# A change to a kernel

A Trainium2 kernel in raw Bass. Each change is traced through the code before it is run; then its result is given, and at the end why.

## The inputs

From the reference program:

~~~python
D_MODEL = 1024
BATCH = 1
SEQ = 512
DEPTH = 1
N_META = 16
D_MIX = D_MODEL
GLA_HEADS = 4
GLA_DK = D_MIX // 4 // GLA_HEADS
GLA_DV = D_MIX // 2 // GLA_HEADS
GLA_RANK = 16
GLA_TAU = 16.0
GLA_CHUNK = 64
GLA_PAD = GLA_CHUNK - N_META
SWA_HEADS = 8
SWA_KV_HEADS = 2
SWA_GROUP = SWA_HEADS // SWA_KV_HEADS
SWA_HD = D_MIX // 2 // SWA_HEADS
SWA_WINDOW = 128
SWA_BLOCK = 128
ROPE_DIM = SWA_HD // 4
ROPE_THETA = 500000.0
D_FF = 4 * D_MODEL
EPS = 1e-5
IN_SIZES = (GLA_HEADS * GLA_DK,
            GLA_HEADS * GLA_DK,
            GLA_HEADS * GLA_DV,
            GLA_HEADS * GLA_DV,
            GLA_RANK,
            SWA_HEADS * SWA_HD,
            SWA_KV_HEADS * SWA_HD,
            SWA_KV_HEADS * SWA_HD)
D_IN = sum(IN_SIZES)
CHUNK = 64
Q_BLOCK = 128
EPS_2 = 1e-6
DA_HEADS = 8
DA_HEAD_DIM = 64
DA_WIDTH = DA_HEADS * 2 * DA_HEAD_DIM
ROPE_THETA_2 = 10000.0
ML_HEADS = 4
ML_WIDTH = D_MODEL
ML_HEAD_DIM = ML_WIDTH // ML_HEADS
CONV_WIDTH = 4
D_FF_2 = 2816
def setup_inputs(seed=0):
    out = dict(first_inputs(seed))
    for name, value in second_inputs(seed + 1).items():
        if name != "x":
            out[name + "_2"] = value
    return out
def setup_inputs(seed=0):
    import zlib
    import numpy as np
    out = dict(_drawn_inputs(seed))
    spreads = {}
    factors = {'norm_mix_w': 2.874,
     'gla_norm_w': 5.855,
     'sinks': 64.0,
     'norm_ff_w': 3.049,
     'lambda_q1_2': 23.524,
     'lambda_k1_2': 64.0,
     'lambda_q2_2': 4.304,
     'lambda_k2_2': 2.802,
     'g_subln_2': 4.623,
     'conv_b_2': 8.0,
     'ml_skip_2': 8.0,
     'g_mlnorm_2': 7.05,
     'g_ff2_2': 3.032}
    for name, (base, spread) in spreads.items():
        noise = np.random.default_rng([zlib.crc32(name.encode()), seed]).standard_normal(out[name].shape)
        drawn = base * np.exp(spread * noise) if base else spread * noise
        out[name] = __import__('jax').numpy.asarray(drawn.astype(out[name].dtype))
    for name, factor in factors.items():
        out[name] = (out[name] * factor).astype(out[name].dtype)
    return out
~~~

## The kernel

This version passes the check below. Parts that the changes do not touch are left out, as marked.

~~~python
from contextlib import ExitStack
import numpy as np
import concourse.bass as bass
from concourse import mybir
F32 = mybir.dt.float32
F32R = mybir.dt.float32r
I32 = mybir.dt.int32
ALU = mybir.AluOpType
ACT = mybir.ActivationFunctionType
AX = mybir.AxisListType
P = 128
T = 512
META = 16
D = 1024
KT = D // P
NB = T // P
NEG = -1.0e30
GH, GDK, GDV, RANK = 4, 64, 128, 16
EPS1 = 1e-5
SH, SKV, SHD = 8, 2, 64
DFF1 = 4096
LEVELS = [64, 32, 16, 8, 4, 2, 1]
PLACED = 3
EPS2 = 1e-6
AH, AHD = 8, 64
MH, MHD = 4, 256
CONV = 4
DFF2 = 2816
LAMBDA_INIT = 0.2
# ... lines 30 to 38 stand in the diff
PAIRED = ["gv", "v"]
SIDE = [("ga", 5 * D + P * j) for j in range(8)] + [("gb", 6 * D + P * j) for j in range(8)] + \
       [("op", 4 * D + P * j) for j in range(8)] + [("xm", 3 * D + P * j) for j in range(8)]
C_IN1 = 0
C_OUT1 = C_IN1 + len(IN1)
C_FF1 = C_OUT1 + KT
G_FF1 = DFF1 // (2 * P)
C_FFA = C_FF1 + 4 * G_FF1
G_FF2 = DFF2 // (2 * P)
C_IN2 = C_FFA + 6 * G_FF2
C_SIDE = C_IN2 + len(IN2)
C_QKV = C_SIDE + len(SIDE)
C_PA = C_QKV + 6
C_PB = C_PA + KT
# ... lines 53 to 59 stand in the diff
    i = np.arange(P)
    out = {"c_ident": np.eye(P, dtype=np.float32)}
    masks = [np.eye(P, dtype=bool)]
    for s in LEVELS:
# ... lines 64 to 94 left out
def build(nc, t, out):
    ctx = ExitStack()
    with ctx:
# ... lines 98 to 101 left out
        bank = [ctx.enter_context(nc.psum_tensor(f"bank{b}", [P, T], F32)) for b in range(8)]
# ... lines 103 to 113 left out
        arena = sb("arena", [P, TILES * T])
        def tl(k, n=1):
            return arena[:, k * T:(k + n) * T]
        def tiles(k, n):
            return tl(k, n).rearrange("p (a t) -> p a t", a=n)
        ident = sb("ident", [P, P])
        ones = sb("ones", [P, P])
# ... lines 121 to 123 left out
        sc = sb("sc", [P, 64])
# ... lines 125 to 131 left out
        def pc(name, k=0):
            return par[:, pcol[name] + k:pcol[name] + k + 1]
# ... lines 134 to 143 left out
        wgu = sb("wgu", [RANK, 256])
# ... lines 145 to 151 left out
        S = {}
        def s(name):
            if name not in S:
                S[name] = sem(name)
            return S[name]
# ... lines 157 to 163 left out
        def cols(w, c0, n=P):
            return w[:, c0:c0 + n].rearrange("(k p) n -> p k n", p=P)
        def source(c):
            if c < C_OUT1:
                name, c0 = IN1[c]
# ... lines 169 to 215 left out
        sq = [tl(36), tl(37)]
# ... lines 217 to 221 left out
        gq, gk = tiles(0, 2), tiles(2, 2)
        gr = tiles(6, 4)
        gv = tl(10, 4).rearrange("p (b v) -> p b v", b=NB)
        sqk = tiles(14, 5)
        sv = tl(19).rearrange("p (b v) -> p b v", b=NB)
        levels = tl(22, 2).bitcast(I32).rearrange("p (l i) -> p l i", l=8)
        window = tl(24)[:, 0:272]
        tabs = sb("tabs", [P, 2, META + T])
        mixo = tiles(27, 8)
        AT = tl(31, 4).rearrange("p (c h i) -> p c h i", c=NB, h=GH)
        DE = [tiles(35, 2), tiles(41, 2)]
        QL, KL = [tiles(37, 2), tiles(26, 2)], [tiles(39, 2), tiles(28, 2)]
        kdT = tl(35, 2).rearrange("p (c k) -> p c k", c=NB)
        on = [tl(41), tl(42)]
        state = tl(0, 4).rearrange("p (c j v) -> p c j v", c=NB, j=2)
        gg = sb("gg", [P, 2, META + T])
        msc = tl(20)
        mk = msc[:, 0:32].rearrange("p (j t) -> p j t", j=2)
        mvT = msc[:, 32:96].rearrange("p (j t) -> p j t", j=4)
        skm = msc[:, 96:112]
        svmT = msc[:, 112:128]
        skmrot = msc[:, 128:144]
        kdm = msc[:, 144:176].rearrange("p (j t) -> p j t", j=2)
        e1m = msc[:, 176:208].rearrange("p (j t) -> p j t", j=2)
        kdmT = msc[0:META, 208:464]
        decay = msc[:, 464:472].rearrange("p (j c) -> p j c", j=2)
        vm = tl(21)[0:META, :]
        svm = tl(24)[0:META, 272:400]
        lrT = sb("lrT", [RANK, META + T])
        T1 = tiles(4, 2)
        rot = tiles(26, 5)
        SW = [tl(k, 5)[:, 0:2176].rearrange("p (u k) -> p u k", u=8) for k in (0, 35)]
        PT = tl(5, 6).rearrange("p (u q) -> p u q", u=6)
# ... lines 255 to 262 left out
        ssg, rsg = small[:, 40:56], small[:, 56:72]
# ... lines 264 to 266 left out
        A, B, E = tiles(0, 8), tiles(8, 8), tiles(32, 8)
# ... lines 268 to 279 left out
        after = sb("after", [P, P])
# ... lines 281 to 310 left out
        def _(sp):
# ... lines 312 to 314 left out
            def load(c):
# ... lines 316 to 318 left out
                for src, at in parts:
                    dst = stage[:, c % STAGES, :].rearrange("p (k n) -> p k n", k=src.shape[1] if at is None else KT)
                    if at is not None:
                        dst = dst[at[0], at[1], :] if C_OUT1 <= c < C_FF1 else dst[:, :, at[0]:at[1]]
                    sp.dma_start(dst, src).then_inc(landed[c % STAGES], 16)
            def load_ffn(c0, i, static, steps):
                for j, src in enumerate(steps):
                    c = c0 + j
                    sp.wait_ge(chunk_lo, c - STAGES + 1)
                    dst = stage[:, (static + j) % STAGES, :]
                    if src.shape[-1] == P:
                        dst = dst.rearrange("p (k n) -> p k n", k=KT)
# ... lines 331 to 374 left out
        def _(act):
# ... lines 376 to 398 left out
            def square(k, kt):
                act.wait_ge(H_added, norm_H[k] + kt + 1)
                dst = sq[kt % 2]
                if k in SUMMED:
                    if kt == 0:
                        dst = sq_sum
# ... lines 405 to 413 left out
            def norm(k, first=0):
# ... lines 415 to 421 left out
                if k == 2:
                    act.wait_ge(s("var23"), 1)
                    A_(std, std, ACT.Sqrt).then_inc(s("std_ready"), 1)
                    A_(std2, bank[7][:, :], ACT.Sqrt, scale=1.0 / D, bias=e).then_inc(s("std_ready"), 1)
                    k = 3
                else:
                    A_(std, bank[7][:, :], ACT.Sqrt, scale=1.0 / D, bias=e).then_inc(s("std_ready"), 1)
# ... lines 429 to 439 left out
            A_(std5, ss5, ACT.Sqrt, scale=1.0 / D, bias=eps[:, 0:1]).then_inc(s("std_ready"), 1)
            hi(0)
            for kt in range(5, KT):
                act.wait_ge(s("xt_done"), kt + 1)
                A_(H[:, kt, :], bank[kt % 4][:, :], ACT.Copy).then_inc(s("start_copied"), 1)
            act.wait_ge(s("xt_out"), PAR_OUT)
            for kt in range(KT):
                act.wait_ge(s("xt_done"), turned_at(kt))
                A_(xhi[:, kt, :], bank[4 + kt % 4][:, :], ACT.Copy, scale=pc("norm_mix_w", kt)).then_inc(s("x_rounded"), 1)
# ... lines 449 to 451 left out
            A_(mhi[:, :, :], um[:, :, :], ACT.Copy).then_inc(s("start_copied"), 1)
            act.wait_ge(s("lam_sums"), 1)
            A_(lam[:, 2:4], lam[:, 0:2], ACT.Exp).then_inc(s("lam_exp"), 1)
            A_(silu_c, par[:, pcol["c_2"]:pcol["c_2"] + KT], ACT.Silu).then_inc(s("silu_c"), 1)
            def level_decay(lv):
# ... lines 457 to 476 stand in the diff
                    A_(dst, pm[0:RANK] if name == "lr" else pm, ACT.Copy)
                if name == "gk":
                    ins = A_(gk[:, j, :], b, ACT.Copy)
                elif name == "lr":
                    ins = A_(lrT[:, META:], b[0:RANK, :], ACT.Copy)
                elif name == "gq":
                    ins = A_(gq[:, j, :], b, ACT.Copy, scale=GDK ** -0.5)
# ... lines 484 to 490 stand in the diff
                    ins = A_(sqk[:, 4, :], b, ACT.Copy)
                elif name == "sv":
                    ins = A_(tl(25), b, ACT.Copy)
                elif name == "sq":
                    ins = A_(sqk[:, j, :], b, ACT.Copy, scale=SHD ** -0.5)
# ... lines 496 to 557 stand in the diff
                m = b % 2
                act.wait_ge(s("sw_nm"), b + 1)
                A_(es[m], es[m], ACT.Exp)
                k0 = P if b == 0 else 0
                for u in range(SH):
                    link(A_(SW[m][:, u, k0:], SW[m][:, u, k0:], ACT.Exp, bias=nm[m][:, u:u + 1], accum_out=rs[m][:, u:u + 1]))
                A_(rs[m], rs[m], ACT.Copy).then_inc(s("sw_exp"), 1)
            sw_exp(0)
            sw_exp(1)
            for b in range(NB):
                if b:
                    act.wait_ge(s("sw_o"), b)
                for n, (g, kb) in enumerate(turns(b)):
                    act.wait_ge(s("sw_pt"), turned[b] + n + 1)
                    src, dst = bank[4 + (turned[b] + n) % 2], PT[:, 3 * g + kb, :]
# ... lines 573 to 579 left out
            act.wait_ge(s("gla_mix"), NB)
# ... lines 581 to 587 left out
            def ffn1_group(g, chunk, last=False):
                hi(*chunk(0))
                for j in range(2):
# ... lines 591 to 593 left out
                    A_(hidhi[:, j, :], act_t[j], ACT.Square).then_inc(hid_rounded, 1)
# ... lines 595 to 633 left out
            def rot_dma(bt):
                src = (A, B)[bt // 2][:, 4 * (bt % 2):4 * (bt % 2) + 4, :]
# ... lines 636 to 676 left out
            def group_out(g):
                b, hh = divmod(g, 2)
                act.wait_ge(s("oat_done"), g + 1)
                A_(A[:, 4 * hh:4 * hh + 4, b * P:(b + 1) * P], bank[7][:, :].rearrange("p (h q) -> p h q", h=4), ACT.Copy,
                   scale=sc[:, 63:64]).then_inc(s("ya_out"), 1)
# ... lines 682 to 821 left out
        def _(pe):
            mm = nc.tensor.matmul
# ... lines 824 to 852 left out
            def project_pair(c, outs):
                wait_split(c + 1)
                for b in range(NB):
                    for kt in range(KT):
                        hi2, lo2 = (x[:, c % SPLITS:c % SPLITS + 2, kt * P:(kt + 1) * P] for x in (whi, wlo))
                        ins = three(outs[b // 2][:, (b % 2) * 2 * P:(b % 2 + 1) * 2 * P], xhi[:, kt, b * P:(b + 1) * P],
                                    xlo[:, kt, b * P:(b + 1) * P], hi2, lo2, kt == 0, kt == KT - 1)
                return ins
            def norm(k, free):
                for semaphore, value in free:
                    pe.wait_ge(semaphore, value)
                if k in SUMMED:
                    pe.wait_ge(s("sq_summed"), 5 * SUMMED[k] + 5)
                    mm(bank[7][:, :], ones[:, :], sq_sum, start=True, stop=False).then_inc(s("sq_used"), 1)
                    if k == 2:
                        pe.wait_ge(s("sqg_summed"), 5)
                        mm(bank[6][:, :], ones[:, :], sqg_sum, start=True, stop=False).then_inc(s("sqg_used"), 1)
                    for m in range(2):
                        pe.wait_ge(s("sq_ready"), 8 * IDX[k] + 7 + m)
                        mm(bank[7][:, :], ones[:, :], sq[m], start=False, stop=(m == 1)).then_inc(s("sq_used"), 1)
                        if k == 2:
                            pe.wait_ge(s("sqg_ready"), 7 + m)
                            mm(bank[6][:, :], ones[:, :], sqg[m], start=False, stop=(m == 1)).then_inc(s("sqg_used"), 1)
# ... lines 876 to 886 left out
            nc.tensor.transpose(bank[7][:, 124:196], tl(11)[0:72, 0:P], ident[0:72, 0:72]).then_inc(s("xt_done"), 1)
# ... lines 888 to 896 left out
            for kt in range(KT):
                ins = nc.tensor.transpose(bank[3][:, kt * META:(kt + 1) * META], mnorm[:, kt * P:(kt + 1) * P], ident[0:META, 0:META])
            ins.then_inc(s("xt_done"), 1)
            def project_turning(c, out):
                wait_split(c)
                for kt in range(KT):
                    pe.wait_ge(x_ready, kt + 1)
                    if kt + 4 < KT:
# ... lines 905 to 998 stand in the diff
                    if i >= 4:
                        pe.wait_ge(s("sw_sd"), i - 3)
                    r0, out = 64 * (h // 4), bank[2 * (h // 4) + h % 2]
# ... lines 1002 to 1009 stand in the diff
                if b == 0:
                    pe.wait_ge(s("gla_mix"), NB)
                for n, (g, kb) in enumerate(turns(b)):
# ... lines 1013 to 1015 left out
                    out, k0, rows = bank[4 + i % 2], (0, P + META, P)[kb], (P, P, META)[kb]
# ... lines 1017 to 1036 left out
            def ffn_group(g, base, per, hb, hid0, first, filling=None, static=None, before_down=None):
                n1 = per - 2
                c0, st = (g * per + base), static
                if first:
                    project_two(c0, [bank[0][:, :], bank[1][:, :]], filling, 2 if n1 == 2 else 0)
                for j in range(2 if first else 0, n1):
                    if not first:
                        pe.wait_ge(H_added, g * 8 + (hb - 8 + 4 + j + 1))
                    project(c0 + j, bank[j][:, :], static=st + j).then_inc(chunk_done, 1)
# ... lines 1046 to 1160 left out
            for k in range(6):
# ... lines 1162 to 1164 left out
                for q in range(4):
# ... lines 1166 to 1168 left out
                    for kt in range(2):
                        if k % 4 == 0 or m == 0 or m == 2:
                            pe.wait_ge(x_ready, 8 * (5 if m < 2 else 6) + 2 * head + kt + 1)
                        col = (2 * (q // 2) + kt) * MHD + e * P
# ... lines 1173 to 1279 left out
        def _(dve):
            V = nc.vector
            link = Link(dve, s("dve_link"))
            def lo(c, static=None):
                static = c if static is None else static
                if isinstance(c, int):
                    if c >= CHUNKS:
                        return
                    dve.wait_ge(chunk_hi, c + 1)
                else:
                    i, per, base = c
                    dve.wait_ge(chunk_hi, i * per + (base + 1))
                V.tensor_tensor(wlo[:, static % SPLITS, :], stage[:, static % STAGES, :],
                                whi[:, static % SPLITS, :].bitcast(F32), ALU.subtract).then_inc(chunk_lo, 1)
# ... lines 1294 to 1358 left out
            dve.wait_ge(s("const_loaded"), 16 * 13)
# ... lines 1360 to 1363 left out
            V.tensor_copy(junk[:, 0:1], sc[:, 1:2]).then_inc(s("lam_sums"), 1)
# ... lines 1365 to 1371 left out
            V.tensor_copy(sc[:, 60:61], sc[:, 1:2]).then_inc(s("rot_zero"), 1)
            def rotate(x, r, cos, sin):
                link(V.tensor_tensor(x, x, cos, ALU.mult))
                link(V.tensor_tensor(r, r, sin, ALU.mult))
                return V.tensor_tensor(x, x, r, ALU.add)
            bx = gg[:, :, META:]
# ... lines 1378 to 1380 left out
            def diff(lv):
                n = LEVELS[lv]
                if lv >= 2:
                    dve.wait_ge(s("ql_ready"), lv - 1)
                first, second = halves(bx, n)
                d1, d2 = halves(DE[lv % 2], n)
                r = first[:, :, :, n - 1:n].to_broadcast([P, 2, T // (2 * n), n])
                V.tensor_tensor(d1, r, first, ALU.subtract)
                V.tensor_tensor(d2, second, r, ALU.subtract).then_inc(s("diff_ready"), 1)
            def scale(lv):
                dve.wait_ge(s("decay_ready"), lv + 1)
                if lv >= 2:
                    dve.wait_ge(s("lv_done"), lv)
                n = LEVELS[lv]
# ... lines 1395 to 1425 stand in the diff
                dve.wait_ge(s("lv_done"), n + 1)
# ... lines 1427 to 1487 stand in the diff
                    dve.wait_ge(s("sw_pt"), turned[b - 1])
                for n, h in enumerate(HEADS):
                    dve.wait_ge(s("sw_s"), b * SH + n + 1)
                    V.tensor_tensor_reduce(SW[m][:, h, k0:], bank[2 * (h // 4) + h % 2][:, k0:272], window[:, k0:], 1.0,
                                           sinks[:, h:h + 1], ALU.add, ALU.max, mx[m][:, h:h + 1]).then_inc(s("sw_sd"), 1)
                dve.wait_ge(s("sw_sd"), SH * (b + 1))
                link(V.tensor_scalar(nm[m], mx[m], -1.0, None, ALU.mult))
                V.tensor_tensor(es[m], sinks[:, :], nm[m], ALU.add).then_inc(s("sw_nm"), 1)
# ... lines 1496 to 1502 stand in the diff
                rd, k0 = rden[b % 2], P if b == 0 else 0
                link(V.tensor_tensor(rd, rs[b % 2], es[b % 2], ALU.add))
                link(V.reciprocal(rd, rd))
                p = SW[b % 2][:, :, k0:]
                V.tensor_tensor(p, p, rd.unsqueeze(2).to_broadcast([P, SH, 272 - k0]), ALU.mult).then_inc(s("sw_p"), 1)
# ... lines 1508 to 1512 left out
            def sum_square(k, kt):
# ... lines 1514 to 1517 left out
                V.tensor_tensor(sq_sum, sq_sum, sq[kt % 2], ALU.add).then_inc(s("sq_summed"), 1)
# ... lines 1519 to 1932 left out
~~~

## The check

Each version is built for the chip and then run in the instruction-level simulator with its race detector on. The run must end, and the outputs must be finite and agree with the reference within bounds. A version can fail by a data race, a semaphore race, a deadlock, NaN or inf, wrong values, a read of memory that it has not written, or a refusal by the build. The simulator fills memory that was never written with NaN and refuses most reads of bytes that still belong to an earlier tile.

## Change 1, to the kernel above

~~~diff
--- before.py
+++ after.py
@@ -30,9 +30,12 @@
 FFN_RES = 0.5
 STAGES, SPLITS, AHEAD = 3, 4, 3
 SQ0 = 1552
-IN1 = ([("gk", 256 + P * j) for j in range(2)] + [("lr", 1536), ("gq", 0)]
-       + [("gv", 512 + P * j) for j in range(4)] + [("gq", P), ("sk", 2064), ("sv", 2192)]
-       + [("sq", SQ0 + 64 * j) for j in range(4)] + [("gr", 1024 + P * j) for j in range(4)])
+IN1 = ([("lr", 1536)] + [("gk", 256 + P * j) for j in range(2)] + [("gq", P * j) for j in range(2)] + [("sk", 2064), ("sv", 2192)]
+       + [("sq", SQ0 + 64 * j) for j in range(4)] + [("gr", 1024)] + [("gv", 512 + P * j) for j in range(4)]
+       + [("gr", 1024 + P * j) for j in range(1, 4)])
+SV_TURN = 8
+def in1_slot(c):
+    return c + (c > SV_TURN)
 WITH_META = ["gk", "lr", "gv", "sk", "sv"]
 IN2 = ([("q", P * j) for j in range(8)] + [("k", D + P * j) for j in range(7)] + [("v", 2 * D + P * j) for j in range(8)]
        + [("k", D + P * 7)])
@@ -53,7 +56,7 @@
 C_OUT2 = C_PB + KT
 C_FFB = C_OUT2 + KT
 CHUNKS = C_FFB + 6 * G_FF2
-assert (C_IN1 + 4) % 2 == 0 and (C_IN2 + 15) % 2 == 0 and SPLITS % 2 == 0
+assert (C_IN1 + 12) % 2 == 0 and (C_IN2 + 15) % 2 == 0 and SPLITS % 2 == 0
 PARAMS = ["norm_mix_w", "norm_ff_w", "final_norm_w", "g_ff1_2", "g_mix_2", "g_ff2_2", "g_final_2", "conv_b_2",
           "conv_w_2", "ml_skip_2", "g_mlnorm_2", "c_2", "b_gate", "gla_norm_w", "g_subln_2", "b_ada_2"]
 def shape_constants():
@@ -457,20 +460,84 @@
                 act.wait_ge(s("diff_ready"), lv + 1)
                 d = DE[lv % 2]
                 A_(d, d, ACT.Exp, scale=1 / 16.0).then_inc(s("decay_ready"), 1)
+            def place(n):
+                w = LEVELS[n - 1]
+                act.wait_ge(s("selected"), n)
+                act.wait_ge(s("lv_done"), n + 1)
+                for k0 in range(0, P, 2 * w):
+                    for par_ in range(2):
+                        for cp in range(2):
+                            src = bank[4 + 2 * par_ + cp][:, :].rearrange("p (c h i) -> p c h i", c=2, h=2)
+                            ins = A_(AT[k0:k0 + w, 2 * cp:2 * cp + 2, par_::2, k0 + w:k0 + 2 * w],
+                                     src[k0:k0 + w, :, :, k0 + w:k0 + 2 * w], ACT.Copy)
+                ins.then_inc(s("selected"), 1)
+            def soft_gate():
+                act.wait_ge(s("z_ready"), 1)
+                for j in range(2):
+                    A_(T1[:, j, :], bank[5 + j][:, :], ACT.Abs, bias=pc("b_gate", j))
+                    link(A_(e1m[:, j, :], bank[7][:, j * META:(j + 1) * META], ACT.Abs, bias=pc("b_gate", j)))
+                A_(T1, T1, ACT.Exp, scale=-1.0)
+                link(A_(e1m, e1m, ACT.Exp, scale=-1.0))
+                A_(T1, T1, ACT.Ln, bias=1.0)
+                A_(e1m, e1m, ACT.Ln, bias=1.0).then_inc(s("softplus"), 1)
+            def fetch_rotated():
+                act.wait_ge(s("rot_zero"), 1)
+                act.wait_ge(s("in1_out"), in1_slot(10) + 1)
+                act.wait_ge(s("lv_done"), len(LEVELS) + 1)
+                for hb in (0, 64):
+                    for x, y in ((0, 8), (8, 0)):
+                        act.dma_start(rot[hb + x:hb + x + 8, :, :], sqk[hb + y:hb + y + 8, :, :]).then_inc(s("rot_in"), 16)
+                        act.dma_start(skmrot[hb + x:hb + x + 8, :], skm[hb + y:hb + y + 8, :]).then_inc(s("rot_in"), 16)
+            def key_decays():
+                act.wait_ge(s("kdiff_ready"), 1)
+                A_(DE[1], DE[1], ACT.Exp, scale=1 / 16.0)
+                act.wait_ge(s("ql_ready"), len(LEVELS))
+                A_(DE[0], gg[:, :, META:], ACT.Exp, scale=1 / 16.0)
+                A_(e1m, e1m, ACT.Exp, scale=1 / 16.0)
+                A_(decay, gg[:, :, META + P - 1::P], ACT.Exp, scale=1 / 16.0).then_inc(s("kdecay_ready"), 1)
+            def take_turned():
+                act.wait_ge(s("kt_done"), 1)
+                for q in range(2):
+                    A_(kdT[:, 2 * q:2 * q + 2, :], bank[4 + q][:, :].rearrange("p (c k) -> p c k", c=2), ACT.Copy)
+                A_(kdmT, bank[6][0:META, 0:256], ACT.Copy)
+                A_(svm, bank[6][0:META, 256:384], ACT.Copy)
+                A_(vm, bank[7][0:META, :], ACT.Copy).then_inc(s("kt_out"), 1)
+            def out_squares():
+                for c in range(NB):
+                    act.wait_ge(s("o_done"), c + 1)
+                    for h in range(GH):
+                        link(A_(tl(35)[:, 0:P], bank[4 + c][:, h * P:(h + 1) * P], ACT.Square,
+                                accum_out=ssg[:, c * GH + h:c * GH + h + 1]))
+                A_(tl(35)[:, 0:1], ssg[:, 0:1], ACT.Copy).then_inc(s("oss"), 1)
             nmeta = 0
             for c, (name, c0) in enumerate(IN1):
                 hi(c + AHEAD)
+                if c == 12:
+                    key_decays()
+                if c == 14:
+                    fetch_rotated()
                 if name in PAIRED and c % 2 == 0:
                     continue
+                if c == 5:
+                    level_decay(1)
+                if 7 <= c <= 11:
+                    level_decay(c - 5)
+                if 7 <= c < 7 + PLACED:
+                    place(c - 6)
+                if c == 16:
+                    take_turned()
+                if c == 18:
+                    out_squares()
                 act.wait_ge(chunk_done, c + 1)
-                b = bank[c % 4][:, :]
+                sl = in1_slot(c)
+                b = bank[sl % 3][:, :]
                 j = sum(1 for x in IN1[:c] if x[0] == name)
                 if name == "gv":
                     for jj in (j - 1, j):
-                        A_(mvT[:, jj, :], bank[4][:, nmeta * META:(nmeta + 1) * META], ACT.Copy)
+                        A_(mvT[:, jj, :], bank[3][:, nmeta * META:(nmeta + 1) * META], ACT.Copy)
                         nmeta += 1
                 elif name in WITH_META:
-                    pm = bank[4][:, nmeta * META:(nmeta + 1) * META]
+                    pm = bank[3][:, nmeta * META:(nmeta + 1) * META]
                     nmeta += 1
                     dst = {"gk": lambda: mk[:, j, :], "lr": lambda: lrT[:, 0:META],
                            "sk": lambda: skm, "sv": lambda: svmT}[name]()
@@ -484,7 +551,7 @@
                 elif name == "gv":
                     for x in range(2):
                         ins = A_(gv[:, 2 * x:2 * x + 2, (j - 1) * P:(j + 1) * P],
-                                 bank[(c - 1 + x) % 4][:, :].rearrange("p (b v) -> p b v", b=2), ACT.Copy)
+                                 bank[(sl - 1 + x) % 3][:, :].rearrange("p (b v) -> p b v", b=2), ACT.Copy)
                         if x == 0:
                             ins.then_inc(s("in1_out"), 1)
                 elif name == "sk":
@@ -496,62 +563,14 @@
                 elif name == "gr":
                     ins = A_(gr[:, j, :], b, ACT.Silu)
                 ins.then_inc(s("in1_out"), 1)
-                if name == "sq" and j == 2:
+                if c == SV_TURN:
                     act.wait_ge(s("sv_t"), 1)
-                    A_(sv, bank[5][:, :].rearrange("p (b v) -> p b v", b=NB), ACT.Copy).then_inc(s("sv_out"), 1)
-                if name == "gr" and j == 1:
+                    A_(sv, bank[(sl + 1) % 3][:, :].rearrange("p (b v) -> p b v", b=NB), ACT.Copy).then_inc(s("in1_out"), 1)
+                if c == 1:
+                    soft_gate()
+                if c == 4:
                     level_decay(0)
-                if name == "gr" and j == 0:
-                    act.wait_ge(s("rot_zero"), 1)
-                    act.wait_ge(s("in1_out"), c + 1)
-                    for hb in (0, 64):
-                        for x, y in ((0, 8), (8, 0)):
-                            act.dma_start(rot[hb + x:hb + x + 8, :, :], sqk[hb + y:hb + y + 8, :, :]).then_inc(s("rot_in"), 16)
-                            act.dma_start(skmrot[hb + x:hb + x + 8, :], skm[hb + y:hb + y + 8, :]).then_inc(s("rot_in"), 16)
-                if c == 7:
-                    act.wait_ge(s("z_ready"), 1)
-                    for j in range(2):
-                        A_(T1[:, j, :], bank[5 + j][:, :], ACT.Abs, bias=pc("b_gate", j))
-                        link(A_(e1m[:, j, :], bank[7][:, j * META:(j + 1) * META], ACT.Abs, bias=pc("b_gate", j)))
-                    A_(T1, T1, ACT.Exp, scale=-1.0)
-                    link(A_(e1m, e1m, ACT.Exp, scale=-1.0))
-                    A_(T1, T1, ACT.Ln, bias=1.0)
-                    A_(e1m, e1m, ACT.Ln, bias=1.0).then_inc(s("softplus"), 1)
-            def place(n):
-                w = LEVELS[n - 1]
-                act.wait_ge(s("selected"), n)
-                act.wait_ge(s("lv_done"), n + 1)
-                for k0 in range(0, P, 2 * w):
-                    for par_ in range(2):
-                        for cp in range(2):
-                            src = bank[4 * (n % 2) + 2 * par_ + cp][:, :].rearrange("p (c h i) -> p c h i", c=2, h=2)
-                            ins = A_(AT[k0:k0 + w, 2 * cp:2 * cp + 2, par_::2, k0 + w:k0 + 2 * w],
-                                     src[k0:k0 + w, :, :, k0 + w:k0 + 2 * w], ACT.Copy)
-                ins.then_inc(s("selected"), 1)
-            for lv in range(1, len(LEVELS)):
-                level_decay(lv)
-                if 2 <= lv <= PLACED + 1:
-                    place(lv - 1)
-            act.wait_ge(s("kdiff_ready"), 1)
-            A_(DE[1], DE[1], ACT.Exp, scale=1 / 16.0)
-            act.wait_ge(s("ql_ready"), len(LEVELS))
-            A_(DE[0], gg[:, :, META:], ACT.Exp, scale=1 / 16.0)
-            A_(e1m, e1m, ACT.Exp, scale=1 / 16.0)
-            A_(decay, gg[:, :, META + P - 1::P], ACT.Exp, scale=1 / 16.0).then_inc(s("kdecay_ready"), 1)
-            act.wait_ge(s("kt_done"), 1)
-            act.wait_ge(s("kd_made"), 1)
-            for q in range(2):
-                A_(kdT[:, 2 * q:2 * q + 2, :], bank[q][:, :].rearrange("p (c k) -> p c k", c=2), ACT.Copy)
-            A_(kdmT, bank[2][0:META, 0:256], ACT.Copy)
-            A_(svm, bank[2][0:META, 256:384], ACT.Copy)
-            A_(vm, bank[3][0:META, :], ACT.Copy).then_inc(s("kt_out"), 1)
             A_(small[:, 255:256], eps[:, 0:1], ACT.Sqrt)
-            for c in range(NB):
-                act.wait_ge(s("o_done"), c + 1)
-                for h in range(GH):
-                    link(A_(tl(35)[:, 0:P], bank[c][:, h * P:(h + 1) * P], ACT.Square,
-                            accum_out=ssg[:, c * GH + h:c * GH + h + 1]))
-            A_(tl(35)[:, 0:1], ssg[:, 0:1], ACT.Copy).then_inc(s("oss"), 1)
             act.wait_ge(s("ovar"), 1)
             A_(rsg, ssg, ACT.Sqrt).then_inc(s("ostd"), 1)
             def sw_exp(b):
@@ -905,94 +924,99 @@
                         turn_rows(kt + 4)
                     ins = three(out, *w(c, kt), xhi[:, kt, :], xlo[:, kt, :], kt == 0, kt == KT - 1)
                 return ins
+            def gate_low_rank():
+                pe.wait_ge(s("in1_out"), 1)
+                pe.wait_ge(s("const_loaded"), 16 * 13)
+                for j in range(2):
+                    g = wgu[:, j * P:(j + 1) * P]
+                    mm(bank[5 + j][:, :], g, lrT[:, META:], start=True, stop=True)
+                    ins = mm(bank[7][:, j * META:(j + 1) * META], g, lrT[:, 0:META], start=True, stop=True)
+                ins.then_inc(s("z_ready"), 1)
+            def level(n):
+                if n == 0:
+                    q, k = gq, gk
+                    pe.wait_ge(s("in1_out"), 5)
+                    pe.wait_ge(s("g_ready"), 1)
+                else:
+                    q, k = QL[(n - 1) % 2], KL[(n - 1) % 2]
+                    pe.wait_ge(s("ql_ready"), n)
+                    pe.wait_ge(s("selected"), n)
+                for c in range(NB):
+                    for h in range(GH):
+                        r0, j, t0 = 64 * (h % 2), h // 2, c * P
+                        col = ((c % 2) * 2 + j) * P
+                        ins = mm(bank[4 + 2 * (h % 2) + c // 2][:, col:col + P], k[r0:r0 + 64, j, t0:t0 + P],
+                                 q[r0:r0 + 64, j, t0:t0 + P], start=True, stop=True)
+                ins.then_inc(s("lv_done"), 1)
+            def turn_keys():
+                pe.wait_ge(s("kd_made"), 1)
+                pe.wait_ge(s("selected"), 8)
+                for c in range(NB):
+                    for j in range(2):
+                        nc.tensor.transpose(bank[4 + c // 2][:, (c % 2) * 256 + j * P:(c % 2) * 256 + (j + 1) * P],
+                                            DE[1][:, j, c * P:(c + 1) * P], ident[:, :])
+                for j in range(2):
+                    nc.tensor.transpose(bank[6][0:META, j * P:(j + 1) * P], kdm[:, j, :], ident[:, :])
+                nc.tensor.transpose(bank[6][0:META, 256:384], svmT, ident[:, :])
+                pe.wait_ge(s("in1_out"), in1_slot(15) + 1)
+                for j in range(4):
+                    ins = nc.tensor.transpose(bank[7][0:META, j * P:(j + 1) * P], mvT[:, j, :], ident[:, :])
+                ins.then_inc(s("kt_done"), 1)
+            def state_parts():
+                pe.wait_ge(s("kt_out"), 1)
+                for n in range(NB):
+                    for j in range(2):
+                        k, v = (kdmT[:, j * P:(j + 1) * P], vm) if n == 0 else (kdT[:, n - 1, j * P:(j + 1) * P], gv[:, n - 1, :])
+                        ins = mm(bank[4 + n][:, j * 256:(j + 1) * 256], k, v[:, j * 256:(j + 1) * 256], start=True, stop=True)
+                ins.then_inc(s("st_done"), 1)
+            def linear_out():
+                pe.wait_ge(s("st_ready"), 1)
+                for c in range(NB):
+                    for j in range(2):
+                        mm(bank[4 + c][:, j * 256:(j + 1) * 256], T1[:, j, c * P:(c + 1) * P], state[:, c, j, :],
+                           start=(j == 0), stop=False, skip_group_check=True)
+                    for h in range(GH):
+                        ins = mm(bank[4 + c][:, h * P:(h + 1) * P], AT[:, c, h, :], gv[:, c, h * P:(h + 1) * P],
+                                 start=False, stop=(h == GH - 1), skip_group_check=True)
+                    ins.then_inc(s("o_done"), 1)
             nmeta = 0
             for c, (name, c0) in enumerate(IN1):
-                out = bank[c % 4][:, :]
-                if name in PAIRED and c % 2:
+                sl, paired = in1_slot(c), name in PAIRED
+                out = bank[sl % 3][:, :]
+                if paired and c % 2:
                     continue
-                if c >= 4:
-                    pe.wait_ge(s("in1_out"), c - 3 + (name in PAIRED))
-                if name in PAIRED:
-                    project_pair(c, [bank[c % 4], bank[(c + 1) % 4]])
+                if sl + paired >= 3:
+                    pe.wait_ge(s("in1_out"), sl + paired - 2)
+                if paired:
+                    project_pair(c, [bank[sl % 3], bank[(sl + 1) % 3]])
                 else:
                     ins = project(c, out) if c else project_turning(c, out)
                 if name in WITH_META:
                     if nmeta == 0:
                         pe.wait_ge(s("xm_ready"), 1)
                     else:
-                        pe.wait_ge(s("in1_out"), c)
+                        pe.wait_ge(s("in1_out"), sl)
                     for cc in range(c, c + 1 + (name in PAIRED)):
-                        pm = bank[4][:, nmeta * META:(nmeta + 1) * META]
+                        pm = bank[3][:, nmeta * META:(nmeta + 1) * META]
                         nmeta += 1
                         for kt in range(KT):
                             ins = three(pm, *w(cc, kt), mhi[:, kt, :], mlo[:, kt, :], kt == 0, kt == KT - 1)
                 ins.then_inc(chunk_done, 2 if name in PAIRED else 1)
-                if name == "sq" and c0 == SQ0 + 64:
-                    pe.wait_ge(s("g_ready"), 1)
-                    pe.wait_ge(s("in1_out"), c - 1)
+                if c == SV_TURN:
+                    pe.wait_ge(s("in1_out"), sl - 1)
                     for b in range(NB):
-                        ins = nc.tensor.transpose(bank[5][:, b * P:(b + 1) * P], tl(25)[:, b * P:(b + 1) * P], ident[:, :])
+                        ins = nc.tensor.transpose(bank[(sl + 1) % 3][:, b * P:(b + 1) * P], tl(25)[:, b * P:(b + 1) * P], ident[:, :])
                     ins.then_inc(s("sv_t"), 1)
-                if c == 6:
-                    pe.wait_ge(s("in1_out"), 3)
-                    pe.wait_ge(s("const_loaded"), 16 * 13)
-                    for j in range(2):
-                        g = wgu[:, j * P:(j + 1) * P]
-                        mm(bank[5 + j][:, :], g, lrT[:, META:], start=True, stop=True)
-                        ins = mm(bank[7][:, j * META:(j + 1) * META], g, lrT[:, 0:META], start=True, stop=True)
-                    ins.then_inc(s("z_ready"), 1)
-            def level(n, q, k):
-                for c in range(NB):
-                    for h in range(GH):
-                        r0, j, t0 = 64 * (h % 2), h // 2, c * P
-                        col = ((c % 2) * 2 + j) * P
-                        ins = mm(bank[4 * (n % 2) + 2 * (h % 2) + c // 2][:, col:col + P], k[r0:r0 + 64, j, t0:t0 + P],
-                                 q[r0:r0 + 64, j, t0:t0 + P], start=True, stop=True)
-                ins.then_inc(s("lv_done"), 1)
-            pe.wait_ge(s("in1_out"), len(IN1))
-            pe.wait_ge(s("sv_out"), 1)
-            pe.wait_ge(s("g_ready"), 1)
-            level(0, gq, gk)
-            for lv in range(len(LEVELS)):
-                pe.wait_ge(s("ql_ready"), lv + 1)
-                if lv >= 1:
-                    pe.wait_ge(s("selected"), lv)
-                level(lv + 1, QL[lv % 2], KL[lv % 2])
-            pe.wait_ge(s("kd_made"), 1)
-            pe.wait_ge(s("selected"), 7)
-            for c in range(NB):
-                for j in range(2):
-                    nc.tensor.transpose(bank[c // 2][:, (c % 2) * 256 + j * P:(c % 2) * 256 + (j + 1) * P],
-                                        KL[1][:, j, c * P:(c + 1) * P], ident[:, :])
-            for j in range(2):
-                nc.tensor.transpose(bank[2][0:META, j * P:(j + 1) * P], kdm[:, j, :], ident[:, :])
-            nc.tensor.transpose(bank[2][0:META, 256:384], svmT, ident[:, :])
-            for j in range(4):
-                ins = nc.tensor.transpose(bank[3][0:META, j * P:(j + 1) * P], mvT[:, j, :], ident[:, :])
-            ins.then_inc(s("kt_done"), 1)
-            pe.wait_ge(s("kt_out"), 1)
-            pe.wait_ge(s("selected"), 8)
-            for n in range(NB):
-                for j in range(2):
-                    k, v = (kdmT[:, j * P:(j + 1) * P], vm) if n == 0 else (kdT[:, n - 1, j * P:(j + 1) * P], gv[:, n - 1, :])
-                    ins = mm(bank[4 + n][:, j * 256:(j + 1) * 256], k, v[:, j * 256:(j + 1) * 256], start=True, stop=True)
-            ins.then_inc(s("st_done"), 1)
-            pe.wait_ge(s("st_ready"), 1)
-            for c in range(NB):
-                for j in range(2):
-                    mm(bank[c][:, j * 256:(j + 1) * 256], QL[1][:, j, c * P:(c + 1) * P], state[:, c, j, :],
-                       start=(j == 0), stop=False, skip_group_check=True)
-                for h in range(GH):
-                    ins = mm(bank[c][:, h * P:(h + 1) * P], AT[:, c, h, :], gv[:, c, h * P:(h + 1) * P],
-                             start=False, stop=(h == GH - 1), skip_group_check=True)
-                ins.then_inc(s("o_done"), 1)
-            for c in range(NB):
-                pe.wait_ge(s("on_ready"), c + 1)
-                if c >= 2:
-                    pe.wait_ge(s("gla_mix"), c - 1)
-                for h in range(GH):
-                    ins = nc.tensor.transpose(bank[4 + c % 2][:, h * P:(h + 1) * P], on[c % 2][:, h * P:(h + 1) * P], ident[:, :])
-                ins.then_inc(s("ot_done"), 1)
+                if c == 1:
+                    gate_low_rank()
+                if 5 <= c <= 12:
+                    level(c - 5)
+                if c == 14:
+                    turn_keys()
+                if c == 16:
+                    state_parts()
+                if c == 17:
+                    linear_out()
             def sw_scores(b):
                 for n, h in enumerate(HEADS):
                     i = b * SH + n
@@ -1002,8 +1026,16 @@
                     q = sqk[r0:r0 + 64, h % 4, b * P:(b + 1) * P]
                     k0, at = P if b == 0 else 0, META + (b - 1) * (META + P)
                     mm(out[:, k0:272], q, keys_w[r0:r0 + 64, at + k0:at + 272], start=True, stop=True).then_inc(s("sw_s"), 1)
+            def out_turn(c):
+                pe.wait_ge(s("on_ready"), c + 1)
+                for h in range(GH):
+                    ins = nc.tensor.transpose(bank[4 + c][:, h * P:(h + 1) * P], on[c % 2][:, h * P:(h + 1) * P], ident[:, :])
+                ins.then_inc(s("ot_done"), 1)
             pe.wait_ge(s("rope_done"), 2)
+            pe.wait_ge(s("in1_out"), in1_slot(len(IN1) - 1) + 1)
             sw_scores(0)
+            for c in range(NB):
+                out_turn(c)
             sw_scores(1)
             for b in range(NB):
                 pe.wait_ge(s("sw_p"), b + 1)
@@ -1395,31 +1427,19 @@
                 e1, e2 = halves(DE[lv % 2], n)
                 link(V.tensor_tensor(halves(QL[lv % 2], n)[1], e2, halves(gq, n)[1], ALU.mult))
                 V.tensor_tensor(halves(KL[lv % 2], n)[0], e1, halves(gk, n)[0], ALU.mult).then_inc(s("ql_ready"), 1)
-            for c in range(C_IN1, C_OUT1):
-                lo(c + AHEAD)
-                if c == C_OUT1 - 3:
-                    diff(0)
-                if c == C_OUT1 - 1:
-                    dve.wait_ge(s("in1_out"), 9)
-                    scale(0)
-                if c == C_OUT1 - 2:
-                    dve.wait_ge(s("rot_in"), 8 * 16)
-                    link(rotate(skm, skmrot, tabs[:, 0, 0:META], tabs[:, 1, 0:META]))
-                    rotate(sqk, rot, *(tabs[:, i, META:].unsqueeze(1).to_broadcast([P, 5, T]) for i in range(2)))\
-                        .then_inc(s("rope_done"), 1)
-                if c == 7:
-                    dve.wait_ge(s("softplus"), 1)
-                    for j in range(2):
-                        V.tensor_scalar(gg[:, j, META:], bank[5 + j][:, :], pc("b_gate", j), 0.0, ALU.add, ALU.min)
-                        link(V.tensor_scalar(gg[:, j, 0:META], bank[7][:, j * META:(j + 1) * META], pc("b_gate", j), 0.0, ALU.add, ALU.min))
-                    link(V.tensor_tensor(T1, gg[:, :, META:], T1, ALU.subtract))
-                    link(V.tensor_tensor(e1m, gg[:, :, 0:META], e1m, ALU.subtract))
-                    for j in range(2):
-                        for b in range(NB):
-                            V.tensor_tensor_scan(gg[:, j, META + b * P:META + (b + 1) * P], ones[:, :], T1[:, j, b * P:(b + 1) * P],
-                                                 0.0, ALU.mult, ALU.add)
-                        link(V.tensor_tensor_scan(gg[:, j, 0:META], ones[:, 0:META], e1m[:, j, :], 0.0, ALU.mult, ALU.add))
-                    V.tensor_copy(sc[:, 57:58], sc[:, 1:2]).then_inc(s("g_ready"), 1)
+            def gate_sums():
+                dve.wait_ge(s("softplus"), 1)
+                for j in range(2):
+                    V.tensor_scalar(gg[:, j, META:], bank[5 + j][:, :], pc("b_gate", j), 0.0, ALU.add, ALU.min)
+                    link(V.tensor_scalar(gg[:, j, 0:META], bank[7][:, j * META:(j + 1) * META], pc("b_gate", j), 0.0, ALU.add, ALU.min))
+                link(V.tensor_tensor(T1, gg[:, :, META:], T1, ALU.subtract))
+                link(V.tensor_tensor(e1m, gg[:, :, 0:META], e1m, ALU.subtract))
+                for j in range(2):
+                    for b in range(NB):
+                        V.tensor_tensor_scan(gg[:, j, META + b * P:META + (b + 1) * P], ones[:, :], T1[:, j, b * P:(b + 1) * P],
+                                             0.0, ALU.mult, ALU.add)
+                    link(V.tensor_tensor_scan(gg[:, j, 0:META], ones[:, 0:META], e1m[:, j, :], 0.0, ALU.mult, ALU.add))
+                V.tensor_copy(sc[:, 57:58], sc[:, 1:2]).then_inc(s("g_ready"), 1)
             def select(n):
                 if n == PLACED + 1:
                     dve.wait_ge(s("selected"), n)
@@ -1427,61 +1447,83 @@
                 m = levels[:, n, :].unsqueeze(1).unsqueeze(1).to_broadcast([P, 2, 2, P])
                 for par_ in range(2):
                     for cp in range(2):
-                        src = bank[4 * (n % 2) + 2 * par_ + cp][:, :].rearrange("p (c h i) -> p c h i", c=2, h=2)
+                        src = bank[4 + 2 * par_ + cp][:, :].rearrange("p (c h i) -> p c h i", c=2, h=2)
                         link(V.copy_predicated(AT[:, 2 * cp:2 * cp + 2, par_::2, :], m, src))
                 V.tensor_copy(sc[:, 58:59], sc[:, 1:2]).then_inc(s("selected"), 1)
-            for lv in range(len(LEVELS)):
-                if lv + 1 < len(LEVELS):
-                    diff(lv + 1)
-                else:
-                    last = bx.rearrange("p j (c t) -> p j c t", c=NB)
-                    V.tensor_tensor(DE[1].rearrange("p j (c t) -> p j c t", c=NB),
-                                    last[:, :, :, P - 1:P].to_broadcast([P, 2, NB, P]), last, ALU.subtract)
-                    V.tensor_tensor(e1m, gg[:, :, META - 1:META].to_broadcast([P, 2, META]), gg[:, :, 0:META],
-                                    ALU.subtract).then_inc(s("kdiff_ready"), 1)
-                if lv:
-                    scale(lv)
-                if not 1 <= lv <= PLACED:
-                    select(lv)
-            dve.wait_ge(s("kdecay_ready"), 1)
-            dve.wait_ge(s("lv_done"), 7)
-            link(V.tensor_tensor(KL[1], DE[1], gk, ALU.mult))
-            link(V.tensor_tensor(QL[1], DE[0], gq, ALU.mult))
-            V.tensor_tensor(kdm, e1m, mk, ALU.mult).then_inc(s("kd_made"), 1)
-            select(7)
-            link(V.memset(tl(0, 4), 0.0))
-            dve.wait_ge(s("st_done"), 1)
-            for n in range(NB):
-                for j in range(2):
-                    for hh in range(2):
-                        r, c0 = slice(64 * hh, 64 * hh + 64), 128 * hh
-                        src = bank[4 + n][r, j * 256 + c0:j * 256 + c0 + P]
-                        dst = state[r, n, j, c0:c0 + P]
-                        if n == 0:
-                            ins = V.tensor_copy(dst, src)
-                        else:
-                            ins = V.scalar_tensor_tensor(out=dst, in0=state[r, n - 1, j, c0:c0 + P], scalar=decay[r, j, n - 1:n],
-                                                         in1=src, op0=ALU.mult, op1=ALU.add)
-                link(ins)
-            V.tensor_copy(sc[:, 59:60], sc[:, 1:2]).then_inc(s("st_ready"), 1)
-            dve.wait_ge(s("oss"), 1)
-            V.tensor_scalar(ssg, ssg, 1.0 / GDV, EPS1, ALU.mult, ALU.add).then_inc(s("ovar"), 1)
-            dve.wait_ge(s("ostd"), 1)
-            link(V.reciprocal(rsg, rsg))
-            def normalise(c):
-                V.tensor_tensor(on[c % 2].rearrange("p (h v) -> p h v", h=GH), bank[c][:, :].rearrange("p (h v) -> p h v", h=GH),
-                                rsg[:, c * GH:(c + 1) * GH].unsqueeze(2).to_broadcast([P, GH, P]), ALU.mult).then_inc(s("on_ready"), 1)
-            normalise(0)
-            for c in range(NB):
-                if c + 1 < NB:
-                    normalise(c + 1)
-                dve.wait_ge(s("ot_done"), c + 1)
-                V.scalar_tensor_tensor(out=mixo[:, 0:4, c * P:(c + 1) * P], in0=bank[4 + c % 2][:, :].rearrange("p (h i) -> p h i", h=GH),
-                                       scalar=pc("gla_norm_w"), in1=gr[:, :, c * P:(c + 1) * P],
-                                       op0=ALU.mult, op1=ALU.mult).then_inc(s("gla_mix"), 1)
+            def key_diffs():
+                dve.wait_ge(s("ql_ready"), len(LEVELS) - 1)
+                last = bx.rearrange("p j (c t) -> p j c t", c=NB)
+                V.tensor_tensor(DE[1].rearrange("p j (c t) -> p j c t", c=NB),
+                                last[:, :, :, P - 1:P].to_broadcast([P, 2, NB, P]), last, ALU.subtract)
+                V.tensor_tensor(e1m, gg[:, :, META - 1:META].to_broadcast([P, 2, META]), gg[:, :, 0:META],
+                                ALU.subtract).then_inc(s("kdiff_ready"), 1)
+            def decayed_keys():
+                dve.wait_ge(s("kdecay_ready"), 1)
+                dve.wait_ge(s("lv_done"), 7)
+                link(V.tensor_tensor(DE[1], DE[1], gk, ALU.mult))
+                link(V.tensor_tensor(T1, DE[0], gq, ALU.mult))
+                V.tensor_tensor(kdm, e1m, mk, ALU.mult).then_inc(s("kd_made"), 1)
             kw = keys_w.rearrange("p (b t) -> p b t", b=NB)
-            V.tensor_copy(kw[:, :, 0:META], skm.unsqueeze(1).to_broadcast([P, NB, META]))
-            V.tensor_copy(kw[:, :, META:], sqk[:, 4, :].rearrange("p (b t) -> p b t", b=NB)).then_inc(s("rope_done"), 1)
+            def rope():
+                dve.wait_ge(s("rot_in"), 8 * 16)
+                link(rotate(skm, skmrot, tabs[:, 0, 0:META], tabs[:, 1, 0:META]))
+                rotate(sqk, rot, *(tabs[:, i, META:].unsqueeze(1).to_broadcast([P, 5, T]) for i in range(2)))\
+                    .then_inc(s("rope_done"), 1)
+            def window_keys():
+                dve.wait_ge(s("rope_done"), 1)
+                V.tensor_copy(kw[:, :, 0:META], skm.unsqueeze(1).to_broadcast([P, NB, META]))
+                V.tensor_copy(kw[:, :, META:], sqk[:, 4, :].rearrange("p (b t) -> p b t", b=NB)).then_inc(s("rope_done"), 1)
+            def states():
+                link(V.memset(tl(0, 4), 0.0))
+                dve.wait_ge(s("st_done"), 1)
+                for n in range(NB):
+                    for j in range(2):
+                        for hh in range(2):
+                            r, c0 = slice(64 * hh, 64 * hh + 64), 128 * hh
+                            src = bank[4 + n][r, j * 256 + c0:j * 256 + c0 + P]
+                            dst = state[r, n, j, c0:c0 + P]
+                            if n == 0:
+                                ins = V.tensor_copy(dst, src)
+                            else:
+                                ins = V.scalar_tensor_tensor(out=dst, in0=state[r, n - 1, j, c0:c0 + P], scalar=decay[r, j, n - 1:n],
+                                                             in1=src, op0=ALU.mult, op1=ALU.add)
+                    link(ins)
+                V.tensor_copy(sc[:, 59:60], sc[:, 1:2]).then_inc(s("st_ready"), 1)
+            for c in range(C_IN1, C_OUT1):
+                lo(c + AHEAD)
+                if c == 3:
+                    gate_sums()
+                    diff(0)
+                elif c == 4:
+                    diff(1)
+                elif c == 5:
+                    dve.wait_ge(s("in1_out"), 5)
+                    scale(0)
+                elif c == 6:
+                    select(0)
+                    scale(1)
+                    diff(2)
+                elif c in (7, 8, 9):
+                    scale(c - 5)
+                    diff(c - 4)
+                elif c == 10:
+                    select(4)
+                    scale(5)
+                    diff(6)
+                elif c == 11:
+                    select(5)
+                    scale(6)
+                    key_diffs()
+                elif c == 12:
+                    select(6)
+                    decayed_keys()
+                elif c == 14:
+                    select(7)
+                    rope()
+                elif c == 15:
+                    window_keys()
+                elif c == 17:
+                    states()
             def sw_mask(b):
                 k0, m = P if b == 0 else 0, b % 2
                 if b >= 2:
@@ -1496,7 +1538,22 @@
             def sw_mix(b):
                 dve.wait_ge(s("sw_o"), b + 1)
                 V.tensor_copy(mixo[:, 4:8, b * P:(b + 1) * P], bank[6 + b % 2][:, :].rearrange("p (i q) -> p i q", i=4)).then_inc(s("sw_mix"), 1)
+            def normalise(c):
+                V.tensor_tensor(on[c % 2].rearrange("p (h v) -> p h v", h=GH), bank[4 + c][:, :].rearrange("p (h v) -> p h v", h=GH),
+                                rsg[:, c * GH:(c + 1) * GH].unsqueeze(2).to_broadcast([P, GH, P]), ALU.mult).then_inc(s("on_ready"), 1)
+            dve.wait_ge(s("oss"), 1)
+            V.tensor_scalar(ssg, ssg, 1.0 / GDV, EPS1, ALU.mult, ALU.add).then_inc(s("ovar"), 1)
             sw_mask(0)
+            dve.wait_ge(s("ostd"), 1)
+            link(V.reciprocal(rsg, rsg))
+            normalise(0)
+            for c in range(NB):
+                if c + 1 < NB:
+                    normalise(c + 1)
+                dve.wait_ge(s("ot_done"), c + 1)
+                V.scalar_tensor_tensor(out=mixo[:, 0:4, c * P:(c + 1) * P], in0=bank[4 + c][:, :].rearrange("p (h i) -> p h i", h=GH),
+                                       scalar=pc("gla_norm_w"), in1=gr[:, :, c * P:(c + 1) * P],
+                                       op0=ALU.mult, op1=ALU.mult).then_inc(s("gla_mix"), 1)
             sw_mask(1)
             for b in range(NB):
                 dve.wait_ge(s("sw_exp"), b + 1)
~~~

### Trace

**Step 1. The diff, hunk by hunk.**
- `IN1` is reordered: 0 lr; 1-2 gk; 3-4 gq; 5 sk; 6 sv; 7-10 sq; 11 gr; 12-15 gv; 16-18 gr. `in1_slot(c)` adds one after c=8. The assert now covers chunk 12.
- ACT: helpers run inside the chunk loop. Projections use a ring of three banks, meta columns use bank 3, levels use banks 4-7. `sv_out` is folded into `in1_out`.
- PE: gate, levels, key turns, states and linear outputs are interleaved. The decayed query is T1 and the decayed key is DE[1]. `out_turn` goes to bank 4+c.
- DVE: the same work is scheduled by c. Rope moves after the levels, window keys move ahead of the states, and normalising moves after `sw_mask(0)`.

**Step 2. Counts and pairing.** Old and new `IN1` both hold 19 chunks. Pairs start at 12 and 14, so their SPLITS slots are (0,1) and (2,3), adjacent for `project_pair`. The meta projections number 1+2+1+1+4 = 9, or 144 columns of bank 3. Every column start agrees with the input sizes.

**Step 3. Can the three-bank ring be overwritten early?** `in1_out` stands at slot+1 after each chunk, and the sv turn supplies count 10.
- c=0..2 use banks 0..2; c=3 waits for 1.
- c=8 is slot 8, bank 2. The turn uses bank 0 (slot 9) and waits for 7, which covers slot 6 in bank 0 and also the write of `tl(25)` at c=6.
- c=9 is slot 10, bank 1, and waits for 8.
- c=12 is slots 13,14, banks 1,2, and waits for 12, covering slots 10 and 11. ACT at c=13 reads `(sl - 1 + x) % 3` = 1,2.
- c=14 uses banks 0,1 and waits for 14. Slot 13 signals through the x==0 increment.
- c=18 is slot 19, bank 1, and waits for 17.
The ring holds.

**Step 4. Meta in bank 3.** The first use waits for `xm_ready`, which must follow `um`, the product of the earlier bank 3 transposes; the lines that copy them are left out. Later uses wait for `in1_out >= sl`: 1 at c=1, 13 at c=12, 15 at c=14. ACT's previous bank 3 reads are then complete, so no PE/ACT bank collision arises. The softmax scores take bank 3 only after `in1_out` 20.

**Step 5. Is the early gate safe?** `gate_low_rank` at c=1 waits for `in1_out` 1, which is lrT, and for the constants. Banks 5-7 held turned x; c=0 waited for all eight `x_ready`. ACT's `soft_gate` follows its c=1 evacuation, and PE issues the gate after chunk 1, so the two do not wait in a cycle. DVE at c=3 waits for `softplus`; `level(0)` waits for `g_ready` before overwriting banks 5-7. T1 (tiles 4,5) is written earlier than before; the start-phase owners of those tiles are in omitted lines.

**Step 6. First levels.** ACT c=4 `level_decay(0)` needs `diff_ready` 1, from DVE c=3, whose `lo(6)` needs `hi(6)` issued at ACT c=3. ACT c=5 needs `diff_ready` 2 from DVE c=4, where `lo(7)` has `hi(7)` already. DVE c=5 waits for `in1_out` 5 (gk and gq), then makes `ql_ready` 1. PE c=5 issues level 0. DVE c=6 runs `select(0)` (selected 1), `scale(1)` and `diff(2)`, which waits for `ql_ready` 1 before reusing DE[0]. PE c=6 runs level 1 with `ql_ready` 1 and `selected` 1.

**Step 7. Middle levels.** ACT c=7 runs `place(1)`: selected 1, `lv_done` 2. PE c=7 level 2 needs `ql_ready` 2 and selected 2, both available. DVE c=7 `scale(2)` waits for `lv_done` 2 before rewriting QL[0]. At c=9, `place(3)` needs `lv_done` 4 from PE c=8, and PE c=9 level 4 needs selected 4. At c=10 DVE's `select(4)` waits for selected 4 and `lv_done` 5. One bank set suffices because level n requires selected n. The two engines that increment `selected` are chained by their waits, so no semaphore race follows.

**Step 8. Last levels and decay.** DVE c=11: `select(5)`, `scale(6)`, and `key_diffs`, which waits for `ql_ready` 6, protecting DE[1]. ACT c=12 `key_decays` precedes the paired `continue`, so it is not skipped; it waits for `ql_ready` 7 before writing DE[0]. DVE c=12 selects 6 and makes kd. PE c=12 issues `chunk_done` 14 before level 7, which needs selected 7. `level` covers c=12, the processed half of its pair. No cycle.

**Step 9. Does rot lose its zeros?** KL[0], KL[1] are tiles 26-29 and now overwrite rot before the DMA fills 16 rows of each half. `fetch_rotated` waits for `lv_done` 8, so ordering holds. The other rows contain finite KL values; rope adds `r * sin`. Correctness needs sin = 0 on rows that do not rotate. The table lines are left out. Those rows must be unchanged by rotation, so a zero table is natural, but it is not shown. DVE waits for `rot_in` 128 = 8 × 16.

**Step 10. Turned keys.** ACT's removed `kd_made` wait guarded kdT (tiles 35,36, DE[0]) against DVE reads. PE waits for `kd_made` before `kt_done`, so ACT inherits it. `turn_keys` waits for `in1_out` 17: ACT c=15 needs `chunk_done` 16, incremented before `turn_keys`. `hi(18)` needs at most that too. `state_parts` waits for `kt_out`, freeing banks 4-7.

**Step 11. States and outputs.** DVE c=17 clears tiles 0-3 after `lv_done` 8 and after its own linked reads. `lo(20)` needs `hi(20)` at the start of ACT c=17, with chunk 16 done. PE c=17 then gets `st_ready`. In each bank 4+c the start on j=0 clears the bank's written-bits, j=1 overwrites, and the heads accumulate. ACT c=18 squares after `o_done`; its scratch `tl(35)` no longer has a kdT reader.

**Step 12. Attention overlap.** SW[0] covers tiles 0-4, including part of T1. DVE waits for `oss`, hence `o_done` 4, first. PE has issued `sw_scores(0)` before `out_turn(0)`, so DVE's mask precedes `normalise(0)` without a cycle. `normalise(2)` rewrites `on[0]` after `ot_done` 1. `out_turn(c)` writes bank 4+c only after that bank's normalise. PT overlaps gr, and PE still waits for `gla_mix` NB. The placement of `keys_w` is omitted; its write now precedes the linear output.

**Step 13. Weighing.** Counts, bank reuse and cross-engine waits all close. The riskiest new access is rot over KL's remains, closed for order by `act.wait_ge(s("lv_done"), len(LEVELS) + 1)` and for value only by an unseen sine table. A wrong value there, or a collision with `keys_w`, would be the first fault. The forecast is a pass.

Verdict before the run: it passes the check (chance of passing: 82 in 100).

### Result

The version passed the check. It also gave the right result on a Trainium2 chip.

## Why change 1 passed

A near version failed with a data race:

~~~text
RaceCondition: Single-core race (core 0)
WRITE(arena) without proper synchronization with prior op WRITE(arena) which is DVE instruction #126, but this WRITE is only synchronized with DVE instructions through #124. The current op is SDMA packets on HWDGE queue of Activation (qActDynamicHW) engines 0,1,2,3,4,5,6,7 (#1 on engine 0).
Prior Instruction I-9726 : DVE TensorTensor wait:S[dve_link]>=39 out=[dt.float32@arena_set+13312:[[22016, 128], [1, 1024]]] in=[dt.float32@arena_set+17920:[[22016, 128], [1, 1024]], dt.float32@arena_set:[[22016, 128], [1, 1024]]] op=AluOpType.mult  update:S[dve_link]++1
[cut]
~~~

From that version to this one:

~~~diff
--- before.py
+++ after.py
@@ -974,5 +974,5 @@
                 for c in range(NB):
                     for j in range(2):
-                        mm(bank[4 + c][:, j * 256:(j + 1) * 256], QL[1][:, j, c * P:(c + 1) * P], state[:, c, j, :],
+                        mm(bank[4 + c][:, j * 256:(j + 1) * 256], T1[:, j, c * P:(c + 1) * P], state[:, c, j, :],
                            start=(j == 0), stop=False, skip_group_check=True)
                     for h in range(GH):
@@ -1462,5 +1462,5 @@
                 dve.wait_ge(s("lv_done"), 7)
                 link(V.tensor_tensor(DE[1], DE[1], gk, ALU.mult))
-                link(V.tensor_tensor(QL[1], DE[0], gq, ALU.mult))
+                link(V.tensor_tensor(T1, DE[0], gq, ALU.mult))
                 V.tensor_tensor(kdm, e1m, mk, ALU.mult).then_inc(s("kd_made"), 1)
             kw = keys_w.rearrange("p (b t) -> p b t", b=NB)
~~~

`rot` is tiles 26-30 and `QL[1]` is tiles 26-27. The change moves the rotation DMAs after the levels, and `fetch_rotated` waits for `act.wait_ge(s("lv_done"), len(LEVELS) + 1)`, a count of 8. The last level product in `QL[1]` is `scale(5)`, giving `ql_ready` 6; PE waits for that before level 6, so count 8 covers it.

It does not cover `decayed_keys`. Level 7 waits for `ql_ready` 7 and `selected` 7, which `scale(6)` and `select(6)` give before `decayed_keys` runs. The line that keeps this safe is `link(V.tensor_tensor(T1, DE[0], gq, ALU.mult))`: T1 is tiles 4-5, outside `rot`.

In the near version that product went to `QL[1]`. The message names it: output offset 13312 = 26 × 512, inputs at 17920 = 35 × 512 (`DE[0]`) and 0 (`gq`), DVE #126, while the Activation-queue DMA was ordered only through #124. Rule, from code and message: a semaphore orders only the work before its increment. `linear_out` would also have read `QL[1]` after the DMA and rope wrote there (not run).

T1 lasts long enough: `st_ready` orders its write before PE reads it, and `sw_mask(0)` follows `oss`. The old kernel issued the DMAs at the first `gr`, before level 1's products.

The trace in hindsight. The decisive place was step 9, rot against the level buffers, with step 12 for T1's lifetime. Step 9 is false in "KL[0], KL[1] are tiles 26-29": `KL[0]` is tiles 39-40; tiles 26-27 are `QL[1]` and 28-29 are `KL[1]`. It therefore never asked where the decayed query goes, though step 1 noted T1. Its "ordering holds" is true only because that write left `QL[1]`. The omitted sine table (step 9), `keys_w` placement (step 12), the start-phase owners of T1 (step 5) and `um` copies (step 4) rested on unseen lines; the simulator pass settles them for this check, and the chip run gave the right result. Step 10's need of `hi(18)` was also unseen.

To carry over. When a DMA into reused tiles is moved past other work, list every write to those tiles by tile number and check that the awaited count follows the last one, not merely the last level.
